# A change to a kernel

A Trainium2 kernel in Tile. Each change is traced through the code before it is run; then its result is given, and at the end why.

## The inputs

From the reference program:

~~~python
D_MODEL = 1024
BATCH = 1
SEQ = 512
DEPTH = 2
GRID_W = 64
CTX_LEN = 256
HEAD_DIM = 64
MIX_WIDTH = 1024
N_MOD = 9
FFN_HIDDEN = 2816
NORM_EPS = 1e-6
FOURIER_GROUPS = 4
FOURIER_WIDTH = FOURIER_GROUPS * HEAD_DIM
GLA_HEADS = 6
GLA_DK = 64
GLA_DV = 128
GLA_GATE_RANK = 16
GLA_TAU = 16.0
GLA_CHUNK = 64
CONV_GROUPS = 4
CONV_WIDTH = CONV_GROUPS * HEAD_DIM
CONV_TAPS = 3
DIFF_HEADS = 6
DIFF_DV = 2 * HEAD_DIM
Q_BLOCK = 128
ROPE_THETA = 10000.0
ROPE_AXIS_DIM = HEAD_DIM // 2
N_EVEN = (DEPTH + 1) // 2
N_ODD = DEPTH // 2
EVEN_SPLITS = (FOURIER_WIDTH, GLA_HEADS * GLA_DK, GLA_HEADS * GLA_DK, GLA_HEADS * GLA_DV, GLA_HEADS * GLA_DV, GLA_GATE_RANK, GLA_GATE_RANK)
EVEN_IN = sum(EVEN_SPLITS)
ODD_SPLITS = (CONV_WIDTH, CONV_WIDTH, CONV_WIDTH, DIFF_HEADS * 2 * HEAD_DIM, DIFF_HEADS * 2 * HEAD_DIM, DIFF_HEADS * DIFF_DV)
ODD_IN = sum(ODD_SPLITS)
kernel_name = 'hybrid_fnet_gla_shortconv_diffattn_prefix_dit'
~~~

The reference program's inputs, by name, type and shape:

~~~text
x: float32 [1, 512, 1024]
c: float32 [1, 1024]
ctx: float32 [1, 256, 1024]
c_ctx: float32 [1024]
ada_w: float32 [2, 1024, 9216]
ada_b: float32 [2, 9216]
norm_ffn1: float32 [2, 1024]
norm_mix: float32 [2, 1024]
norm_ffn2: float32 [2, 1024]
ffn1_w_in: float32 [2, 1024, 5632]
ffn1_w_out: float32 [2, 2816, 1024]
ffn2_w_in: float32 [2, 1024, 5632]
ffn2_w_out: float32 [2, 2816, 1024]
mix_w_out: float32 [2, 1024, 1024]
even_w_in: float32 [1, 1024, 2592]
gla_gate_w: float32 [1, 2, 16, 384]
gla_gate_b: float32 [1, 2, 384]
gla_norm: float32 [1, 128]
odd_w_in: float32 [1, 1024, 3072]
conv_w: float32 [1, 3, 256]
conv_b: float32 [1, 256]
lambda_q1: float32 [1, 64]
lambda_k1: float32 [1, 64]
lambda_q2: float32 [1, 64]
lambda_k2: float32 [1, 64]
diff_norm: float32 [1, 128]
final_norm: float32 [1024]
~~~

## The kernel

This version passes the check below. Parts that the changes do not touch are left out, as marked.

~~~python
import math
from contextlib import ExitStack
import numpy as np
import concourse.bass as bass
import concourse.tile as tile
from concourse import bass_utils, mybir
from concourse._compat import with_exitstack
F32 = mybir.dt.float32
F32R = mybir.dt.float32r
AF = mybir.ActivationFunctionType
ALU = mybir.AluOpType
AX = mybir.AxisListType
P = 128
D = 1024
NK = D // P
LAT = 512
CTX = 256
T = LAT + CTX
NT = T // P
HID = 2816
NF = HID // P
EPS = 1e-6
LAM_INIT = 0.8 - 0.6 * math.exp(-0.3)
TAU = 16.0
HD = 64
CB = 130
LATP = (0, LAT, 0)
CTXP = (LAT, CTX, 1)
PARTS = (LATP, CTXP)
QPARTS = ((0, 256, 0), (256, 256, 0), (512, 256, 1))
NSLOT = 36
NRAW = 3
NWSP = 10
GROUPS = ((0, 6), (6, 12), (12, 18), (18, 22))
PV_NORM = 0
PV_FINAL = 48
PV_GLA = 56
PV_DIFF = 57
PV_CW = 58
PV_CB = 64
PV_ADAB = 66
PV_COND = PV_ADAB + 144
PV_N = PV_COND + 16
CS_ID = 0
CS_MEAN = 128
CS_SEL = 256
CS_N = 288
GC_TF = 0
GC_TB = CB
GC_MF = 2 * CB
GC_MK = GC_MF + 256
GC_DFT = GC_MK + 256
GC_N = GC_DFT + 256
@with_exitstack
def tile_hybrid_backbone(ctx, tc, xT, pvec, lamv, cst, gcst, rope, dft, gwb, condr, ada_w, ada_t,
# ... lines 56 to 58 left out
    const = ctx.enter_context(tc.tile_pool(name="const", bufs=1))
    slots = ctx.enter_context(tc.tile_pool(name="slots", bufs=NSLOT))
    wraw = ctx.enter_context(tc.tile_pool(name="wraw", bufs=NRAW))
    wsp = ctx.enter_context(tc.tile_pool(name="wsp", bufs=NWSP))
    sm = ctx.enter_context(tc.tile_pool(name="sm", bufs=4))
    psum = {}
    def ps2():
        return psum["two"].tile([P, 1024], F32, name="ps2", tag="ps2")
    def ps1():
        return psum["one"].tile([P, 512], F32, name="ps1", tag="ps1")
    def open_psum(stack, n2, n1):
        psum["two"] = stack.enter_context(tc.tile_pool(name="pp", bufs=n2, space=bass.MemoryType.PSUM))
        psum["one"] = stack.enter_context(tc.tile_pool(name="p1", bufs=n1, space=bass.MemoryType.PSUM))
    def slot(n=T, dt=F32):
        t = slots.tile([P, T], dt, name="sl", tag="sl")
        return t[:, :n]
    def rslot(n=T):
        return slot(n, F32R)
    mm = nc.tensor.matmul
    def f(ap):
        return ap.bitcast(F32)
    def mm3(o, wh, wl, xh, xl, start, stop):
        mm(o, wh, xl, start=start, stop=False)
        mm(o, wl, xh, start=False, stop=False)
        mm(o, wh, xh, start=False, stop=stop)
    def split(src, hi, lo, eng=nc.vector):
        nc.scalar.copy(out=hi, in_=src)
        eng.tensor_tensor(out=lo, in0=src, in1=f(hi), op=ALU.subtract)
    def raw_tile():
        return wraw.tile([P, 1024], F32, name="wraw", tag="wraw")
    def wload(src, n=1024, eng=nc.vector):
        raw = raw_tile()
        dst = raw[:, :n]
        if len(src.shape) == 3:
            dst = dst.rearrange("p (a b) -> p a b", a=src.shape[1])
        nc.sync.dma_start(out=dst, in_=src)
        hi = wsp.tile([P, 1024], F32R, name="wh", tag="w")
        lo = wsp.tile([P, 1024], F32R, name="wl", tag="w")
        split(raw[:, :n], hi[:, :n], lo[:, :n], eng)
        return hi, lo
    pv = const.tile([P, PV_N], F32, name="pv")
    nc.scalar.dma_start(out=pv, in_=pvec)
    h = [const.tile([P, T], F32, name=f"h{k}") for k in range(NK)]
    cs = const.tile([P, CS_N], F32, name="cs")
# ... lines 103 to 105 left out
    ident = cs[:, CS_ID:CS_ID + P]
    meanm = cs[:, CS_MEAN:CS_MEAN + P]
    sel = cs[:, CS_SEL:CS_SEL + 32]
    eps = const.tile([P, 1], F32, name="eps")
    nc.vector.memset(eps, EPS)
    condp = const.tile([P, NK, 32], F32, name="condp")
# ... lines 112 to 114 left out
    mods = [const.tile([P, 72, 2], F32, name=f"mods{i}") for i in range(2)]
    amul = [const.tile([P, 3, NK, 2], F32, name=f"amul{i}") for i in range(2)]
    ada_late = []
    bc = {}
    def open_ada(stack, after):
        pool = stack.enter_context(tc.tile_pool(name="cb", bufs=1))
        cb = pool.tile([P, 2, D], F32, name="cb")
        with tc.issue_after(after.ins):
            nc.scalar.dma_start(out=cb, in_=condr.to_broadcast([P, 2, D]))
            nc.scalar.activation(out=cb, in_=cb, func=AF.Silu)
        bc["c"], bc["junk"] = cb, pool.tile([P, D], F32, name="junk")
    def ada_chunk(layer, q):
        t = raw_tile()
        nc.sync.dma_start(out=t, in_=ada_t[layer, q])
        ada_flush()
        ada_late.append(lambda: ada_dot(layer, q, t))
    def ada_dot(layer, q, t):
        m = mods[layer]
        for c in range(2):
            nc.vector.scalar_tensor_tensor(out=bc["junk"], in0=t, scalar=1.0, in1=bc["c"][:, c, :], op0=ALU.mult,
                                           op1=ALU.mult, accum_out=m[:, q, c:c + 1])
        if q % 4 == 3:
            mods_done(layer, q // 4, m[:, q - 3:q + 1, :])
    def ada_flush():
        while ada_late:
            ada_late.pop(0)()
    def ada_piece(box, layer, n, i):
        kh, ch = divmod(i, 2)
        if i == 0:
            box["ps"] = ps1()
        t = raw_tile() if n in (0, 2) and i % 2 else bc["raw"].tile([P, 1024], F32, name="araw", tag="araw")
# ... lines 146 to 154 left out
    def ada_finish(layer, n, tr):
        trv = tr.rearrange("p (B a c) -> p a B c", a=4, c=32)
        pm = ps1()
        for a in range(4):
            mm(pm[32 * a:32 * a + 32, 0:8], sel, trv[:, a, :, 0:2], start=True, stop=True, tile_position=(0, 32 * a))
        mods_done(layer, n, pm[:, 0:8].rearrange("p (b c) -> p b c", c=2))
# ... lines 161 to 175 left out
    def ada_queue(layer, ns):
        for n in ns:
            box = {}
            for i in range(4):
                fillers.append(lambda box=box, n=n, i=i: ada_piece(box, layer, n, i))
    def ada_chunks(layer, qs):
        for q in qs:
            fillers.append(lambda q=q: ada_chunk(layer, q))
    def fill(count=1):
        for _ in range(count):
            if fillers:
                fillers.pop(0)()
            else:
                ada_flush()
    def use_ln_exp(after):
        with tc.issue_after(after.ins):
            nc.scalar.preload_act_table_set("natural_log_exp_and_others")
    def rsqrt(r, v, scale):
        n = r.shape[-1]
        nc.scalar.activation(out=r, in_=v, func=AF.Ln, bias=eps, scale=scale)
        nc.scalar.activation(out=r, in_=r, func=AF.Exp, scale=-0.5)
        e = slot(n)
        nc.vector.scalar_tensor_tensor(out=e, in0=v, scalar=EPS / scale, in1=r, op0=ALU.add, op1=ALU.mult)
        nc.vector.scalar_tensor_tensor(out=e, in0=e, scalar=-0.5 * scale, in1=r, op0=ALU.mult, op1=ALU.mult)
        nc.vector.scalar_tensor_tensor(out=r, in0=e, scalar=1.5, in1=r, op0=ALU.add, op1=ALU.mult)
    class Norm:
        def __init__(self):
            self.seen = set()
            self.done = set()
            self.a = slot()
            self.r = slot()
        def add(self, d, part, eng=nc.gpsimd):
            t0, n, c = part
            acc = self.a[:, t0:t0 + n]
            src = h[d][:, t0:t0 + n]
            if t0 not in self.seen:
                self.seen.add(t0)
                nc.scalar.activation(out=acc, in_=src, func=AF.Square)
            else:
                sq = slot(n)
                last = nc.scalar.activation(out=sq, in_=src, func=AF.Square)
                if d == NK - 1 and t0 == 0:
                    use_ln_exp(last)
                eng.tensor_tensor(out=acc, in0=acc, in1=sq, op=ALU.add)
        def rstd(self, part):
            t0, n, c = part
            if t0 in self.done:
                return self.r[:, t0:t0 + n]
            self.done.add(t0)
            ps = ps1()
            mm(ps[:, :n], meanm, self.a[:, t0:t0 + n], start=True, stop=True)
            r = self.r[:, t0:t0 + n]
            rsqrt(r, ps[:, :n], 1.0)
            return r
    def new_x():
        return [rslot() for _ in range(NK)], [rslot() for _ in range(NK)]
    def prenorm(xs, norm, part, layer, i, ks=range(NK)):
        t0, n, c = part
        r = norm.rstd(part)
        yield
        tts = {}
        def low(q):
            nc.vector.scalar_tensor_tensor(
                out=xs[1][q][:, t0:t0 + n], in0=tts.pop(q), scalar=mods[layer][:, 24 * i + q, c:c + 1],
                in1=f(xs[0][q][:, t0:t0 + n]), op0=ALU.add, op1=ALU.subtract)
# ... lines 241 to 251 left out
    class Next:
        def __init__(self, layer, i, parts):
            self.layer, self.i, self.parts = layer, i, parts
            self.x = None
            self.gens = []
        def __call__(self, norm, part, ks=range(NK)):
            if self.x is None:
                self.x = new_x()
            self.gens.append(prenorm(self.x, norm, part, self.layer, self.i, ks))
        def step(self):
            if self.gens:
                try:
                    next(self.gens[0])
                except StopIteration:
                    self.gens.pop(0)
        def flush(self):
            while self.gens:
                self.step()
    def finish(norm, part):
        t0, n, c = part
        r = norm.rstd(part)
        yield
        for k in range(NK):
            o = slot(n)
            nc.vector.scalar_tensor_tensor(out=o, in0=h[k][:, t0:t0 + n], scalar=pv[:, PV_FINAL + k:PV_FINAL + k + 1],
                                           in1=r, op0=ALU.mult, op1=ALU.mult)
            nc.sync.dma_start(out=out[:, k, t0:t0 + n], in_=o)
            yield
    class Last(Next):
        def __init__(self):
            self.gens = []
        def __call__(self, norm, part):
            self.gens.append(finish(norm, part))
    def proj(o, xs, w, part):
        t0, n, c = part
        for k in range(NK):
            ws = slice(k * P, k * P + P)
            mm3(o, w[0][:, ws], w[1][:, ws], xs[0][k][:, t0:t0 + n], xs[1][k][:, t0:t0 + n], k == 0, k == NK - 1)
    def act(g, u, t0, n, yh, yl):
        v = slot(n)
        silu = nc.scalar.activation(out=v, in_=g, func=AF.Silu)
        nc.vector.tensor_tensor(out=v, in0=v, in1=u, op=ALU.mult)
        split(v, yh[:, t0:t0 + n], yl[:, t0:t0 + n])
        return silu
    def stepping(nxt, d):
        if d == 2:
            nxt.step()
        elif d > 2:
            nxt.step()
            nxt.step()
    def upd(d, ps, part, gcol, layer):
        t0, n, c = part
        hs = h[d][:, t0:t0 + n]
        nc.vector.scalar_tensor_tensor(out=hs, in0=ps[:, :n], scalar=mods[layer][:, gcol + d, c:c + 1],
                                       in1=hs, op0=ALU.mult, op1=ALU.add)
    def ffn(stack, layer, i, nxt, parts, qparts, on_part, first=None):
        xs = nxt.x
# ... lines 309 to 317 left out
            def first(qi):
                t0, n, c = qparts[qi]
                for i in range(2):
                    proj(ps[qi][:, i * 256:i * 256 + n], xs, w0[i], qparts[qi])
                act(ps[qi][:, 0:n], ps[qi][:, 256:256 + n], t0, n, *y0)
# ... lines 323 to 336 left out
        def f_in(fc):
# ... lines 338 to 348 left out
            return y
        def f_out(ys, f0, f1):
            nf = f1 - f0
            for d in range(NK):
                w = wload(w_out[j, d, :, f0 * P:f1 * P], nf * P)
                for part in parts:
                    t0, n, c = part
                    ps = ps1()
                    for q in range(nf):
                        ws = slice(q * P, q * P + P)
                        mm3(ps[:, :n], w[0][:, ws], w[1][:, ws], ys[q][0][:, t0:t0 + n], ys[q][1][:, t0:t0 + n],
                            q == 0, q == nf - 1)
                    upd(d, ps, part, gcol, layer)
                fill()
        def f_out_last(ys, f0, f1):
            nf = f1 - f0
            per = 1024 // (nf * P)
            ws_ = [wload(w_out[j, d0:d0 + per, :, f0 * P:f1 * P].rearrange("d p c -> p d c"))
                   for d0 in range(0, NK, per)]
            norm = Norm()
            for part in qparts:
                t0, n, c = part
                for d in range(NK):
                    w = ws_[d // per]
                    ps = ps1()
                    for q in range(nf):
                        o0 = (d % per) * nf * P + q * P
                        mm3(ps[:, :n], w[0][:, o0:o0 + P], w[1][:, o0:o0 + P], ys[q][0][:, t0:t0 + n],
                            ys[q][1][:, t0:t0 + n], q == 0, q == nf - 1)
                    upd(d, ps, part, gcol, layer)
                    norm.add(d, part)
                    stepping(on_part, d)
                on_part(norm, part)
        pending = None
        for f0, f1 in GROUPS:
            cur = []
            if f0 == 0:
                silu, cur = first or f_first()
                if fillers:
                    open_ada(stack, silu)
            for fc in range(f0 + len(cur), f1):
                cur.append(f_in(fc))
                if fc == f0 and pending:
                    f_out(*pending)
                    pending = None
            pending = (cur, f0, f1)
        while fillers or ada_late:
            fill()
        f_out_last(*pending)
    def mix_out(layer, kcs, ys, parts, on_part=None):
        w = [wload(w_mix[layer, kc]) for kc in kcs]
        norm = Norm() if on_part else None
        for group in ([[p] for p in parts] if on_part else [parts]):
            for d in range(NK):
                for part in group:
                    t0, n, c = part
                    ps = ps1()
                    ws = slice(d * P, d * P + P)
                    for q in range(len(kcs)):
                        mm3(ps[:, :n], w[q][0][:, ws], w[q][1][:, ws], ys[q][0][:, t0:t0 + n],
                            ys[q][1][:, t0:t0 + n], q == 0, q == len(kcs) - 1)
                    upd(d, ps, part, 40, layer)
                    if norm:
                        norm.add(d, part)
                        stepping(on_part, d)
            if norm:
                on_part(norm, group[0])
    def square(o, tot):
        sq = slot(tot)
        nc.scalar.activation(out=sq, in_=o, func=AF.Square)
        return sq
    def head_norm(o, sq, tot, gain):
        r = slot(tot)
        for t0, n in ((0, LAT), (LAT, tot - LAT)):
            if n:
                ps = ps1()
                mm(ps[:, :n], meanm, sq[:, t0:t0 + n], start=True, stop=True)
                rsqrt(r[:, t0:t0 + n], ps[:, :n], float(D // P))
        nc.vector.scalar_tensor_tensor(out=r, in0=o, scalar=gain, in1=r, op0=ALU.mult, op1=ALU.mult)
        return r
    def proj_full(xs, w):
        ps = ps2()
        for part in PARTS:
            proj(ps[:, part[0]:part[0] + part[1]], xs, w, part)
        return ps[:, :T]
    def proj_tokens(xs, src, evac, nxt=None):
        w = [wload(src[:, i * 1024:(i + 1) * 1024]) for i in range(2)]
        for t2 in range(NT // 2):
            ps = ps1()
            for t in (2 * t2, 2 * t2 + 1):
                o = ps[:, (t % 2) * 256:(t % 2) * 256 + 256]
                ts_ = slice(t * P, t * P + P)
                for k in range(NK):
                    ws = slice(k % 4 * 256, k % 4 * 256 + 256)
                    wh, wl = w[k // 4]
                    mm3(o, xs[0][k][:, ts_], xs[1][k][:, ts_], wh[:, ws], wl[:, ws], k == 0, k == NK - 1)
            evac(t2, ps.rearrange("p (t h v) -> p t h v", t=2, h=2))
            if nxt:
                nxt.flush()
    def even_mixer(nxt, on_part):
        xs = nxt.x
        layer = 0
        with ExitStack() as st:
            ev = st.enter_context(tc.tile_pool(name="ev", bufs=1))
            open_psum(st, 2, 4)
            gc = ev.tile([P, GC_N], F32, name="gc")
            nc.scalar.dma_start(out=gc, in_=gcst)
            one = ev.tile([P, 1], F32, name="one")
            nc.gpsimd.memset(one, 0.0)
            nc.gpsimd.memset(one[32:33, :], 1.0)
            gw = slot()
            nc.scalar.dma_start(out=gw, in_=gwb)
# ... lines 461 to 463 left out
            def gates():
                g = proj_full(xs, wload(w_gate))
                nc.scalar.activation(out=zg, in_=g, func=AF.Identity, bias=one)
            def qk(p, i):
                ps = proj_full(xs, wload(w_even[2 + 2 * p + i]))
                t = slot()
                nc.scalar.copy(out=t, in_=ps)
                st_[p]["qk"[i]] = t
            def vals(p):
                v = [slot(), slot()]
                st_[p]["v"] = v
                def evac(t2, ps):
                    for hh in range(2):
                        nc.vector.tensor_copy(
                            out=v[hh][:, t2 * 256:(t2 + 1) * 256].rearrange("p (t v) -> p t v", t=2), in_=ps[:, :, hh, :])
                proj_tokens(xs, w_ev[p], evac, nxt)
            def gate_r(p, i):
                ps = proj_full(xs, wload(w_even[8 + 2 * p + i]))
                t = slot()
                use_ln_exp(nc.scalar.activation(out=t, in_=ps, func=AF.Silu))
                st_[p]["r", i] = t
# ... lines 485 to 502 left out
            def scaled(p, dr):
# ... lines 504 to 512 left out
                eb = sm.tile([P, NT, 2], F32, name="eb", tag="eb")
# ... lines 514 to 520 left out
                for b in range(2):
                    nc.gpsimd.memset(qz[b][0:64, :, 1, :], 0.0)
                    nc.gpsimd.memset(qz[b][64:128, :, 0, :], 0.0)
                    for hh in range(2):
                        rows = slice(64 * hh, 64 * hh + 64)
                        nc.vector.scalar_tensor_tensor(
                            out=qz[b][rows, :, hh, :],
                            in0=s["q"][rows, b * 384:(b + 1) * 384].rearrange("p (c i) -> p c i", i=P),
                            scalar=HD ** -0.5, in1=ep[rows, 3 * b:3 * b + 3, :], op0=ALU.mult, op1=ALU.mult)
                kd = slot()
                nc.vector.tensor_tensor(out=kd, in0=s["k"], in1=em.rearrange("p c i -> p (c i)"), op=ALU.mult)
                last_i = P - 1 if dr == 0 else 0
                el = sm.tile([P, NT, 1], F32, name="el", tag="el")
                nc.vector.tensor_copy(out=el, in_=ep[:, :, last_i:last_i + 1])
                s["qz", dr], s["kd", dr], s["eb", dr], s["el", dr] = qz, kd, eb, el
            def flip_k(p, dr):
                s = st_[p]
                ptr = ps2()
                for c in range(NT):
                    nc.tensor.transpose(ptr[:, c * P:c * P + P], s["kd", dr][:, c * P:c * P + P], ident)
                kT = slot()
                nc.scalar.copy(out=kT, in_=ptr[:, :T])
                s["kT", dr] = kT
            def states(p, dr):
                s = st_[p]
                kT, eb, el = s["kT", dr], s["eb", dr], s["el", dr]
                order = (4, 5, 0, 1, 2, 3) if dr == 0 else (5, 4, 3, 2, 1, 0)
                sp = slot()
                S = sm.tile([P, P], F32, name="gs", tag="gs")
                us = {}
                for n_, c in enumerate(order[:-1]):
                    if n_ % 4 == 0:
                        u = ps1()
                    us[c] = u[:, (n_ % 4) * P:(n_ % 4) * P + P]
                    for hh in range(2):
                        rows = slice(64 * hh, 64 * hh + 64)
                        mm(us[c][rows, :], kT[:, c * P + 64 * hh:c * P + 64 * hh + 64],
                           s["v"][hh][:, c * P:c * P + P], start=True, stop=True, tile_position=(0, 64 * hh))
                for n_, c in enumerate(order):
# ... lines 560 to 571 left out
            def attend(p, chunks):
# ... lines 573 to 576 left out
                for c in chunks:
# ... lines 578 to 582 left out
                    att = sm.tile([P, 256], F32, name="att", tag="att", bufs=2)
# ... lines 584 to 601 left out
            def normed(p):
                s = st_[p]
                s["y"] = []
                sq = [square(s["o"][hh], T) for hh in range(2)]
                for hh in range(2):
                    rn = head_norm(s["o"][hh], sq[hh], T, pv[:, PV_GLA:PV_GLA + 1])
                    nc.vector.tensor_tensor(out=rn, in0=rn, in1=s["r", hh], op=ALU.mult)
                    yh, yl = rslot(), rslot()
                    split(rn, yh, yl)
                    s["y"].append((yh, yl))
            fz = {}
            def fz_in(i):
                ps = proj_full(xs, wload(w_even[i]))
                t = slot()
                nc.scalar.copy(out=t, in_=ps)
                fz["z", i] = t
# ... lines 618 to 630 left out
            def fz_lat(q):
                if q == 0:
                    fz["y"] = [ps1(), ps1()]
                m, t2 = divmod(q, 2)
                tb = ev.tile([P, 1024], F32, name="tb", tag="tb", bufs=2)
                nc.sync.dma_start(out=tb, in_=dft[:, q * 1024:(q + 1) * 1024])
                for i in range(2):
                    for t in (2 * t2, 2 * t2 + 1):
                        mm(fz["y"][i], fz["p", i][m][:, t * P:t * P + P],
                           tb[:, t % 2 * 512:t % 2 * 512 + 512], start=(m == 0 and t == 0), stop=(m == 1 and t == 3))
            def fz_ctx():
                tb = ev.tile([P, 1024], F32, name="tb", tag="tb", bufs=2)
# ... lines 643 to 712 left out
            normed(2)
            mix_out(layer, (0, 1), fz["out"], PARTS)
            mix_out(layer, (4, 5, 6, 7), st_[1]["y"] + st_[2]["y"], QPARTS, on_part)
    def odd_mixer(nxt, on_part):
        xs = nxt.x
        layer = 1
        L = LAT
        with ExitStack() as st:
            od = st.enter_context(tc.tile_pool(name="od", bufs=1))
            open_psum(st, 2, 4)
            cosT, sinT = slot(L), slot(L)
            nc.scalar.dma_start(out=cosT, in_=rope[:, 0:L])
            nc.scalar.dma_start(out=sinT, in_=rope[:, L:2 * L])
            qz = [od.tile([P, 2, L], F32R, name=f"qz{i}") for i in range(2)]
            for z in qz:
                nc.gpsimd.memset(f(z[0:64, 1, :]), 0.0)
                nc.gpsimd.memset(f(z[64:128, 0, :]), 0.0)
            cv = {}
            def conv_in(i):
                pc_ = ps1()
                proj(pc_, xs, wload(w_odd[2 * i]), LATP)
                zc = slot(L)
                nc.scalar.copy(out=zc, in_=pc_)
                cv["zc", i] = zc
            def conv_gate(i):
                px = ps1()
                proj(px, xs, wload(w_odd[2 * i + 1]), LATP)
                u = slot(L + 2)
                nc.vector.memset(u[:, 0:1], 0.0)
                nc.vector.memset(u[:, L + 1:L + 2], 0.0)
                nc.vector.tensor_tensor(out=u[:, 1:L + 1], in0=cv["zc", i], in1=px, op=ALU.mult)
                y = slot(L)
                cw = PV_CW + 3 * i
                nc.vector.tensor_scalar(out=y, in0=u[:, 0:L], scalar1=pv[:, cw:cw + 1],
                                        scalar2=pv[:, PV_CB + i:PV_CB + i + 1], op0=ALU.mult, op1=ALU.add)
                for t in (1, 2):
                    nc.vector.scalar_tensor_tensor(out=y, in0=u[:, t:t + L], scalar=pv[:, cw + t:cw + t + 1], in1=y,
                                                   op0=ALU.mult, op1=ALU.add)
                cv["y", i] = y
            def conv_out(i):
                pb = ps1()
                proj(pb, xs, wload(w_odd[4 + i]), LATP)
                y = cv["y", i]
                nc.vector.tensor_tensor(out=y, in0=y, in1=pb, op=ALU.mult)
                yh, yl = rslot(L), rslot(L)
                split(y, yh, yl)
                cv["out", i] = (yh, yl)
            swap = list(range(16, 32)) + list(range(16))
            def rotate(src):
                x = slot(L)
                nc.scalar.copy(out=x, in_=src)
                sw = slot(L)
                nc.vector.stream_shuffle(out=sw, in_=x, mask=swap)
                nc.vector.tensor_tensor(out=x, in0=x, in1=cosT, op=ALU.mult)
                nc.vector.tensor_tensor(out=sw, in0=sw, in1=sinT, op=ALU.mult)
                nc.vector.tensor_tensor(out=x, in0=x, in1=sw, op=ALU.add)
                return x
            va = {}
            def values(p):
                vh = [rslot(), rslot()]
                vl = [rslot(), rslot()]
                va[p] = (vh, vl)
                def evac(t2, ps):
                    for hh in range(2):
                        sl = slice(t2 * 256, (t2 + 1) * 256)
                        split(ps[:, :, hh, :], vh[hh][:, sl].rearrange("p (t v) -> p t v", t=2),
                              vl[hh][:, sl].rearrange("p (t v) -> p t v", t=2))
                proj_tokens(xs, w_ov[p], evac, nxt)
            hs = {}
            def query(hd):
                pq = ps1()
                proj(pq, xs, wload(w_odd[6 + 2 * hd]), LATP)
                hs["q", hd] = rotate(pq)
            def query_split(hd):
                x = hs["q", hd]
                for s in range(2):
                    rows = slice(64 * s, 64 * s + 64)
                    split(x[rows], qz[0][rows, s, :], qz[1][rows, s, :])
            def keys(hd):
                w = wload(w_odd[7 + 2 * hd])
                pk, pc = ps1(), ps1()
                proj(pk, xs, w, LATP)
                proj(pc[:, 0:CTX], xs, w, CTXP)
                x = rotate(pk)
                kh, kl = rslot(), rslot()
                split(x, kh[:, 0:L], kl[:, 0:L])
                split(pc[:, 0:CTX], kh[:, L:T], kl[:, L:T])
                hs["k", hd] = (kh, kl)
            def attention(hd):
                vh, vl = va[hd // 2][0][hd % 2], va[hd // 2][1][hd % 2]
                kh, kl = hs["k", hd]
                query_split(hd)
                osb = slot(L)
                aa = {}
                def scores(qc):
                    qs = slice(qc * P, qc * P + P)
                    pr, zz = [], []
                    for s in range(2):
                        ps = ps2()
                        for t0, n, c in PARTS:
                            mm3(ps[:, t0:t0 + n], qz[0][:, s, qs], qz[1][:, s, qs], kh[:, t0:t0 + n],
                                kl[:, t0:t0 + n], True, True)
                        m = sm.tile([P, 1], F32, name="mx", tag="mx")
                        nc.vector.tensor_reduce(out=m, in_=ps[:, :T], axis=AX.X, op=ALU.max)
                        nc.vector.tensor_scalar(out=m, in0=m, scalar1=-(HD ** -0.5), scalar2=None, op0=ALU.mult)
                        pe = slot()
                        z = sm.tile([P, 1], F32, name="zs", tag="zs")
                        nc.scalar.activation(out=pe, in_=ps[:, :T], func=AF.Exp, bias=m, scale=HD ** -0.5,
                                             accum_out=z)
                        nc.vector.reciprocal(out=z, in_=z)
                        pr.append(pe)
                        zz.append(z)
                    nc.vector.tensor_tensor(out=zz[1], in0=zz[1], in1=nlam, op=ALU.mult)
                    nc.vector.tensor_scalar(out=pr[0], in0=pr[0], scalar1=zz[0], scalar2=None, op0=ALU.mult)
                    nc.vector.scalar_tensor_tensor(out=pr[0], in0=pr[1], scalar=zz[1], in1=pr[0],
                                                   op0=ALU.mult, op1=ALU.add)
                    aa[qc] = pr[0]
                def weigh(qp):
                    ah, al = [rslot(512) for _ in range(3)], [rslot(512) for _ in range(3)]
                    for b in range(3):
                        ps = ps1()
                        for kc in (2 * b, 2 * b + 1):
                            for i in range(2):
                                o0 = (kc % 2) * 256 + i * P
                                nc.tensor.transpose(ps[:, o0:o0 + P], aa[2 * qp + i][:, kc * P:kc * P + P], ident)
                        split(ps, ah[b], al[b])
                    po = ps1()
                    for kc in range(NT):
                        vs = slice(kc * P, kc * P + P)
                        as_ = slice(kc % 2 * 256, kc % 2 * 256 + 256)
                        mm3(po[:, 0:256], vh[:, vs], vl[:, vs], ah[kc // 2][:, as_], al[kc // 2][:, as_],
                            kc == 0, kc == NT - 1)
                    nc.scalar.copy(out=osb[:, qp * 256:qp * 256 + 256], in_=po[:, 0:256])
                def finish():
                    rn = head_norm(osb, square(osb, L), L, dg)
                    yh, yl = rslot(L), rslot(L)
                    split(rn, yh, yl)
                    hs["y", hd] = (yh, yl)
                return [lambda: scores(0), lambda: scores(1), lambda: scores(2), lambda: weigh(0), lambda: scores(3),
                        lambda: weigh(1), finish]
            def head_out(p):
                mix_out(layer, (2 + 2 * p, 3 + 2 * p), [hs["y", 2 * p], hs["y", 2 * p + 1]], [LATP])
            dense = [
                [lambda: query(1), lambda: keys(1), lambda: values(1)],
                [lambda: query(2), lambda: keys(2), lambda: conv_in(0)],
                [lambda: query(3), lambda: keys(3), lambda: head_out(0), lambda: conv_gate(0)],
                [lambda: query(4), lambda: keys(4), lambda: values(2)],
                [lambda: query(5), lambda: keys(5), lambda: conv_in(1)],
                [lambda: conv_gate(1), lambda: conv_out(0), lambda: conv_out(1),
                 lambda: mix_out(layer, (0, 1), [cv["out", 0], cv["out", 1]], [LATP])],
            ]
            values(0)
            query(0)
            keys(0)
            prev = None
            for hd in range(6):
                work = list(dense[hd])
                cur = attention(hd)
                for tok in "0 D 1 D 2 3 D 4 D 5 6".split():
                    if tok == "D":
                        if work:
                            work.pop(0)()
                    elif tok[0] == "p":
                        if prev:
                            prev[int(tok[1:])]()
                    else:
                        cur[int(tok)]()
                while work:
                    work.pop(0)()
                prev = cur
            for tok in "0 D 1 D 2 3 D 4 D 5 6".split():
                if tok[0] == "p":
                    prev[int(tok[1:])]()
            mix_out(layer, (4, 5, 6, 7), [hs["y", i] for i in range(2, 6)], QPARTS[:2], on_part)
    def dump(stage):
        if stop_at == stage:
            for k in range(NK):
                nc.sync.dma_start(out=dbg[1][:, k, :], in_=h[k])
            return True
        return False
    def run_ffn(layer, i, cur, parts, qparts, nxt, first=None):
        with ExitStack() as st:
            open_psum(st, 2, 4)
            ffn(st, layer, i, cur, parts, qparts, nxt, first)
            if isinstance(nxt, Last):
                nxt.flush()
    nlam = const.tile([P, 1], F32, name="nlam")
    dg = const.tile([P, 1], F32, name="dg")
# ... lines 901 to 919 left out
    def startup(nxt):
        norm = Norm()
        for part in QPARTS:
            for k in range(NK):
                norm.add(k, part, nc.vector)
        with ExitStack() as st:
            psum["one"] = st.enter_context(tc.tile_pool(name="p1", bufs=8, space=bass.MemoryType.PSUM))
            bc["raw"] = st.enter_context(tc.tile_pool(name="araw", bufs=3))
# ... lines 928 to 946 left out
            def products(fc, pi, ks):
                t0, n, g, u = acc[fc][pi]
                for i, o in enumerate((g, u)):
                    wh, wl = w[fc][i]
                    for k in ks:
                        ws = slice(k * P, k * P + P)
                        mm3(o, wh[:, ws], wl[:, ws], nxt.x[0][k][:, t0:t0 + n], nxt.x[1][k][:, t0:t0 + n],
                            k == 0 and (i == 0 or n == LAT), k == NK - 1 and (i == 1 or n == LAT))
# ... lines 955 to 972 left out
    nxt = Next(0, 0, QPARTS)
    first = startup(nxt)
    ada_chunks(0, range(16, 72))
    cur, nxt = nxt, Next(0, 1, QPARTS)
# ... lines 977 to 979 left out
    cur, nxt = nxt, Next(0, 2, QPARTS)
# ... lines 981 to 984 left out
    cur, nxt = nxt, Next(1, 0, QPARTS)
# ... lines 986 to 989 left out
    cur, nxt = nxt, Next(1, 1, QPARTS)
    run_ffn(1, 0, cur, PARTS, QPARTS, nxt)
    cur, nxt = nxt, Next(1, 2, QPARTS[:2])
# ... lines 993 to 996 left out
def _tables():
# ... lines 998 to 1011 left out
    gcst[:, GC_MF:GC_MF + 256] = np.tile(1.0 + np.eye(P), (1, 2))
    gcst[:, GC_MK:GC_MK + 256] = np.tile((t > i).astype(np.float32), (1, 2))
    cst[:, CS_SEL:CS_SEL + 32] = np.tile(np.eye(32), (4, 1))
# ... lines 1015 to 1024 left out
    def dft(nn):
        a = np.arange(nn)
        ang = 2.0 * np.pi * ((a[:, None] * a[None, :]) % nn) / nn
        return np.cos(ang), np.sin(ang)
    tabs = np.zeros((P, 5120), np.float32)
    for nn, o0 in ((LAT, 0), (CTX, 4096)):
# ... lines 1031 to 1037 left out
        sl = slice(64 * b, 64 * b + 64)
# ... lines 1039 to 1041 left out
def _kcols(w, cols):
    return w[:, cols].reshape(NK, P, len(cols)).transpose(1, 0, 2).reshape(P, NK * len(cols))
# ... lines 1044 to 1047 left out
    def cols(v):
        return v.reshape(-1, P).T
    xT = np.concatenate([a["x"][0], a["ctx"][0]], 0).T.reshape(NK, P, T).transpose(1, 0, 2)
    pv = np.zeros((P, PV_N), f32)
# ... lines 1052 to 1068 left out
        for dr in range(2):
# ... lines 1070 to 1089 left out
    for hd in range(6):
# ... lines 1091 to 1099 left out
def kernel(**inputs):
# ... lines 1101 to 1104 left out
    arrays, args = {}, []
    for name, v in _layout(inputs).items():
        v = np.ascontiguousarray(v)
        arrays[f"in_{name}_dram"] = v
        args.append(nc.dram_tensor(f"in_{name}_dram", v.shape, mybir.dt.from_np(v.dtype), kind="ExternalInput").ap())
    args.append(nc.dram_tensor("out_0_dram", (P, NK, LAT), F32, kind="ExternalOutput").ap())
# ... lines 1111 to 1116 left out
~~~

## The check

Each version is built for the chip and then run in the instruction-level simulator with its race detector on. The run must end, and the outputs must be finite and agree with the reference within bounds. A version can fail by a data race, a semaphore race, a deadlock, NaN or inf, wrong values, a read of memory that it has not written, or a refusal by the build. The simulator fills memory that was never written with NaN and refuses most reads of bytes that still belong to an earlier tile. Tile gives a tile its slot at its first write; tiles of one tag take their slots in the order in which the code first writes them, while other ready work may be reordered; a deadlock over slots is found when the kernel is built.

## Change 1, to the kernel above

~~~diff
--- before.py
+++ after.py
@@ -28,6 +28,17 @@
 CTXP = (LAT, CTX, 1)
 PARTS = (LATP, CTXP)
 QPARTS = ((0, 256, 0), (256, 256, 0), (512, 256, 1))
+END = (256, 256, 0)
+END_PARTS = ((0, 256, 0), END)
+ODD_ORDER = """
+v00 flush v01 q0 v02 k0
+S00 q1 S10 k1 S20 T00 v10 S30 W00 v11 T10 v12
+S01 q2 S11 W10 k2 S21 T01 F0 ci0 S31 W01 cg0 T11
+S02 q3 S12 W11 k3 S22 T02 F1 co0 S32 W02 v20 T12
+S03 q4 S13 W12 k4 S23 T03 F2 mh0 mh1 S33 W03 mh2 mh3 T13 v21
+S04 q5 S14 W13 v22 S24 T04 F3 k5 S34 W04 ci1 T14
+S05 cg1 S15 W14 co1 S25 T05 F4 mc0 S35 W05 mc1 mc2 T15 mc3 W15 F5
+"""
 NSLOT = 36
 NRAW = 3
 NWSP = 10
@@ -74,7 +85,14 @@
         return t[:, :n]
     def rslot(n=T):
         return slot(n, F32R)
-    mm = nc.tensor.matmul
+    pinned = []
+    def pin(ins):
+        if pinned:
+            tc.keep_in_program_order(ins)
+    def mm(*args, **kw):
+        pin(nc.tensor.matmul(*args, **kw))
+    def transpose(o, x):
+        pin(nc.tensor.transpose(o, x, ident))
     def f(ap):
         return ap.bitcast(F32)
     def mm3(o, wh, wl, xh, xl, start, stop):
@@ -267,21 +285,29 @@
         def flush(self):
             while self.gens:
                 self.step()
-    def finish(norm, part):
-        t0, n, c = part
-        r = norm.rstd(part)
-        yield
-        for k in range(NK):
-            o = slot(n)
-            nc.vector.scalar_tensor_tensor(out=o, in0=h[k][:, t0:t0 + n], scalar=pv[:, PV_FINAL + k:PV_FINAL + k + 1],
-                                           in1=r, op0=ALU.mult, op1=ALU.mult)
-            nc.sync.dma_start(out=out[:, k, t0:t0 + n], in_=o)
-            yield
     class Last(Next):
         def __init__(self):
             self.gens = []
+            self.scaled = {}
+        def ready(self, d, part):
+            t0, n, c = part
+            per = 512 // n
+            if d % per == 0:
+                self.scaled[t0, d // per] = slot(512).rearrange("p (d t) -> p d t", t=n)
+            nc.scalar.activation(out=self.scaled[t0, d // per][:, d % per, :], in_=h[d][:, t0:t0 + n],
+                                 func=AF.Identity, scale=pv[:, PV_FINAL + d:PV_FINAL + d + 1])
         def __call__(self, norm, part):
-            self.gens.append(finish(norm, part))
+            self.gens.append(self.finish(norm, part))
+        def finish(self, norm, part):
+            t0, n, c = part
+            per = 512 // n
+            r = norm.rstd(part)
+            yield
+            for i in range(NK // per):
+                o = self.scaled[t0, i]
+                nc.vector.tensor_tensor(out=o, in0=o, in1=r.unsqueeze(1).to_broadcast([P, per, n]), op=ALU.mult)
+                nc.sync.dma_start(out=out[:, i * per:(i + 1) * per, t0:t0 + n], in_=o)
+                yield
     def proj(o, xs, w, part):
         t0, n, c = part
         for k in range(NK):
@@ -366,7 +392,7 @@
             ws_ = [wload(w_out[j, d0:d0 + per, :, f0 * P:f1 * P].rearrange("d p c -> p d c"))
                    for d0 in range(0, NK, per)]
             norm = Norm()
-            for part in qparts:
+            for part in (END_PARTS if isinstance(on_part, Last) else qparts):
                 t0, n, c = part
                 for d in range(NK):
                     w = ws_[d // per]
@@ -376,8 +402,10 @@
                         mm3(ps[:, :n], w[0][:, o0:o0 + P], w[1][:, o0:o0 + P], ys[q][0][:, t0:t0 + n],
                             ys[q][1][:, t0:t0 + n], q == 0, q == nf - 1)
                     upd(d, ps, part, gcol, layer)
-                    norm.add(d, part)
-                    stepping(on_part, d)
+                    norm.add(d, part, nc.vector if part is END else nc.gpsimd)
+                    if isinstance(on_part, Last):
+                        on_part.ready(d, part)
+                    stepping(on_part, d + 1 if isinstance(on_part, Last) else d)
                 on_part(norm, part)
         pending = None
         for f0, f1 in GROUPS:
@@ -431,20 +459,47 @@
         for part in PARTS:
             proj(ps[:, part[0]:part[0] + part[1]], xs, w, part)
         return ps[:, :T]
+    def token_part(xs, w, t2, evac):
+        ps = ps1()
+        for t in (2 * t2, 2 * t2 + 1):
+            o = ps[:, (t % 2) * 256:(t % 2) * 256 + 256]
+            ts_ = slice(t * P, t * P + P)
+            for k in range(NK):
+                ws = slice(k % 4 * 256, k % 4 * 256 + 256)
+                wh, wl = w[k // 4]
+                mm3(o, xs[0][k][:, ts_], xs[1][k][:, ts_], wh[:, ws], wl[:, ws], k == 0, k == NK - 1)
+        evac(t2, ps.rearrange("p (t h v) -> p t h v", t=2, h=2))
+    def halves(src):
+        return [src[:, i * 1024:(i + 1) * 1024] for i in range(2)]
     def proj_tokens(xs, src, evac, nxt=None):
-        w = [wload(src[:, i * 1024:(i + 1) * 1024]) for i in range(2)]
+        w = [wload(x) for x in halves(src)]
         for t2 in range(NT // 2):
-            ps = ps1()
-            for t in (2 * t2, 2 * t2 + 1):
-                o = ps[:, (t % 2) * 256:(t % 2) * 256 + 256]
-                ts_ = slice(t * P, t * P + P)
-                for k in range(NK):
-                    ws = slice(k % 4 * 256, k % 4 * 256 + 256)
-                    wh, wl = w[k // 4]
-                    mm3(o, xs[0][k][:, ts_], xs[1][k][:, ts_], wh[:, ws], wl[:, ws], k == 0, k == NK - 1)
-            evac(t2, ps.rearrange("p (t h v) -> p t h v", t=2, h=2))
+            token_part(xs, w, t2, evac)
             if nxt:
                 nxt.flush()
+    class Weights:
+        def __init__(self, *srcs):
+            self.srcs = srcs
+            self.tiles = []
+    def run_steps(steps):
+        uses = [st[0] if isinstance(st, tuple) else None for st in steps]
+        todo = []
+        for w in uses:
+            if w is not None and w not in todo:
+                todo.append(w)
+        live = 0
+        for i, st in enumerate(steps):
+            w = uses[i]
+            while todo and (w in todo or (i and live + len(todo[0].srcs) <= NWSP // 2)):
+                nw = todo.pop(0)
+                nw.tiles = [wload(x) for x in nw.srcs]
+                live += len(nw.srcs)
+            if w is None:
+                st()
+            else:
+                st[1](w.tiles)
+                if w not in uses[i + 1:]:
+                    live -= len(w.srcs)
     def even_mixer(nxt, on_part):
         xs = nxt.x
         layer = 0
@@ -537,7 +592,7 @@
                 s = st_[p]
                 ptr = ps2()
                 for c in range(NT):
-                    nc.tensor.transpose(ptr[:, c * P:c * P + P], s["kd", dr][:, c * P:c * P + P], ident)
+                    transpose(ptr[:, c * P:c * P + P], s["kd", dr][:, c * P:c * P + P])
                 kT = slot()
                 nc.scalar.copy(out=kT, in_=ptr[:, :T])
                 s["kT", dr] = kT
@@ -728,15 +783,15 @@
                 nc.gpsimd.memset(f(z[0:64, 1, :]), 0.0)
                 nc.gpsimd.memset(f(z[64:128, 0, :]), 0.0)
             cv = {}
-            def conv_in(i):
+            def conv_in(i, w):
                 pc_ = ps1()
-                proj(pc_, xs, wload(w_odd[2 * i]), LATP)
+                proj(pc_, xs, w[0], LATP)
                 zc = slot(L)
                 nc.scalar.copy(out=zc, in_=pc_)
                 cv["zc", i] = zc
-            def conv_gate(i):
+            def conv_gate(i, w):
                 px = ps1()
-                proj(px, xs, wload(w_odd[2 * i + 1]), LATP)
+                proj(px, xs, w[0], LATP)
                 u = slot(L + 2)
                 nc.vector.memset(u[:, 0:1], 0.0)
                 nc.vector.memset(u[:, L + 1:L + 2], 0.0)
@@ -749,9 +804,9 @@
                     nc.vector.scalar_tensor_tensor(out=y, in0=u[:, t:t + L], scalar=pv[:, cw + t:cw + t + 1], in1=y,
                                                    op0=ALU.mult, op1=ALU.add)
                 cv["y", i] = y
-            def conv_out(i):
+            def conv_out(i, w):
                 pb = ps1()
-                proj(pb, xs, wload(w_odd[4 + i]), LATP)
+                proj(pb, xs, w[0], LATP)
                 y = cv["y", i]
                 nc.vector.tensor_tensor(out=y, in0=y, in1=pb, op=ALU.mult)
                 yh, yl = rslot(L), rslot(L)
@@ -768,43 +823,41 @@
                 nc.vector.tensor_tensor(out=x, in0=x, in1=sw, op=ALU.add)
                 return x
             va = {}
-            def values(p):
-                vh = [rslot(), rslot()]
-                vl = [rslot(), rslot()]
-                va[p] = (vh, vl)
+            def values(p, t2, w):
+                if t2 == 0:
+                    va[p] = [rslot(), rslot()], [rslot(), rslot()]
+                vh, vl = va[p]
                 def evac(t2, ps):
                     for hh in range(2):
                         sl = slice(t2 * 256, (t2 + 1) * 256)
                         split(ps[:, :, hh, :], vh[hh][:, sl].rearrange("p (t v) -> p t v", t=2),
                               vl[hh][:, sl].rearrange("p (t v) -> p t v", t=2))
-                proj_tokens(xs, w_ov[p], evac, nxt)
+                token_part(xs, w, t2, evac)
             hs = {}
-            def query(hd):
+            def query(hd, w):
                 pq = ps1()
-                proj(pq, xs, wload(w_odd[6 + 2 * hd]), LATP)
+                proj(pq, xs, w[0], LATP)
                 hs["q", hd] = rotate(pq)
             def query_split(hd):
                 x = hs["q", hd]
                 for s in range(2):
                     rows = slice(64 * s, 64 * s + 64)
                     split(x[rows], qz[0][rows, s, :], qz[1][rows, s, :])
-            def keys(hd):
-                w = wload(w_odd[7 + 2 * hd])
+            def keys(hd, w):
                 pk, pc = ps1(), ps1()
-                proj(pk, xs, w, LATP)
-                proj(pc[:, 0:CTX], xs, w, CTXP)
+                proj(pk, xs, w[0], LATP)
+                proj(pc[:, 0:CTX], xs, w[0], CTXP)
                 x = rotate(pk)
                 kh, kl = rslot(), rslot()
                 split(x, kh[:, 0:L], kl[:, 0:L])
                 split(pc[:, 0:CTX], kh[:, L:T], kl[:, L:T])
                 hs["k", hd] = (kh, kl)
             def attention(hd):
-                vh, vl = va[hd // 2][0][hd % 2], va[hd // 2][1][hd % 2]
-                kh, kl = hs["k", hd]
-                query_split(hd)
-                osb = slot(L)
-                aa = {}
+                aa, at = {}, {}
                 def scores(qc):
+                    if qc == 0:
+                        query_split(hd)
+                    kh, kl = hs["k", hd]
                     qs = slice(qc * P, qc * P + P)
                     pr, zz = [], []
                     for s in range(2):
@@ -827,15 +880,21 @@
                     nc.vector.scalar_tensor_tensor(out=pr[0], in0=pr[1], scalar=zz[1], in1=pr[0],
                                                    op0=ALU.mult, op1=ALU.add)
                     aa[qc] = pr[0]
-                def weigh(qp):
-                    ah, al = [rslot(512) for _ in range(3)], [rslot(512) for _ in range(3)]
+                def turn(qp):
+                    ah, al = at[qp] = [rslot(512) for _ in range(3)], [rslot(512) for _ in range(3)]
                     for b in range(3):
                         ps = ps1()
                         for kc in (2 * b, 2 * b + 1):
                             for i in range(2):
                                 o0 = (kc % 2) * 256 + i * P
-                                nc.tensor.transpose(ps[:, o0:o0 + P], aa[2 * qp + i][:, kc * P:kc * P + P], ident)
+                                transpose(ps[:, o0:o0 + P], aa[2 * qp + i][:, kc * P:kc * P + P])
                         split(ps, ah[b], al[b])
+                def weigh(qp):
+                    if qp == 0:
+                        aa["o"] = slot(L)
+                    osb = aa["o"]
+                    ah, al = at[qp]
+                    vh, vl = va[hd // 2][0][hd % 2], va[hd // 2][1][hd % 2]
                     po = ps1()
                     for kc in range(NT):
                         vs = slice(kc * P, kc * P + P)
@@ -843,46 +902,57 @@
                         mm3(po[:, 0:256], vh[:, vs], vl[:, vs], ah[kc // 2][:, as_], al[kc // 2][:, as_],
                             kc == 0, kc == NT - 1)
                     nc.scalar.copy(out=osb[:, qp * 256:qp * 256 + 256], in_=po[:, 0:256])
+                    if qp == 1:
+                        aa["sq"] = square(osb, L)
                 def finish():
-                    rn = head_norm(osb, square(osb, L), L, dg)
+                    rn = head_norm(aa["o"], aa["sq"], L, dg)
                     yh, yl = rslot(L), rslot(L)
                     split(rn, yh, yl)
                     hs["y", hd] = (yh, yl)
-                return [lambda: scores(0), lambda: scores(1), lambda: scores(2), lambda: weigh(0), lambda: scores(3),
-                        lambda: weigh(1), finish]
-            def head_out(p):
-                mix_out(layer, (2 + 2 * p, 3 + 2 * p), [hs["y", 2 * p], hs["y", 2 * p + 1]], [LATP])
-            dense = [
-                [lambda: query(1), lambda: keys(1), lambda: values(1)],
-                [lambda: query(2), lambda: keys(2), lambda: conv_in(0)],
-                [lambda: query(3), lambda: keys(3), lambda: head_out(0), lambda: conv_gate(0)],
-                [lambda: query(4), lambda: keys(4), lambda: values(2)],
-                [lambda: query(5), lambda: keys(5), lambda: conv_in(1)],
-                [lambda: conv_gate(1), lambda: conv_out(0), lambda: conv_out(1),
-                 lambda: mix_out(layer, (0, 1), [cv["out", 0], cv["out", 1]], [LATP])],
-            ]
-            values(0)
-            query(0)
-            keys(0)
-            prev = None
+                steps = {f"S{q}": (lambda q=q: scores(q)) for q in range(4)}
+                for q in range(2):
+                    steps[f"T{q}"] = lambda q=q: turn(q)
+                    steps[f"W{q}"] = lambda q=q: weigh(q)
+                steps["F"] = finish
+                return steps
+            def mix_part(kcs, ys, ds, w):
+                for d in ds:
+                    ps = ps1()
+                    ws = slice(d * P, d * P + P)
+                    for q in range(len(kcs)):
+                        yh, yl = ys()[q]
+                        mm3(ps, w[q][0][:, ws], w[q][1][:, ws], yh, yl, q == 0, q == len(kcs) - 1)
+                    upd(d, ps, LATP, 40, layer)
+            wv = [Weights(*halves(w_ov[p])) for p in range(3)]
+            wh = Weights(w_mix[layer, 2], w_mix[layer, 3])
+            wc = Weights(w_mix[layer, 0], w_mix[layer, 1])
+            D = {}
             for hd in range(6):
-                work = list(dense[hd])
-                cur = attention(hd)
-                for tok in "0 D 1 D 2 3 D 4 D 5 6".split():
-                    if tok == "D":
-                        if work:
-                            work.pop(0)()
-                    elif tok[0] == "p":
-                        if prev:
-                            prev[int(tok[1:])]()
-                    else:
-                        cur[int(tok)]()
-                while work:
-                    work.pop(0)()
-                prev = cur
-            for tok in "0 D 1 D 2 3 D 4 D 5 6".split():
-                if tok[0] == "p":
-                    prev[int(tok[1:])]()
+                D[f"q{hd}"] = Weights(w_odd[6 + 2 * hd]), lambda w, hd=hd: query(hd, w)
+                D[f"k{hd}"] = Weights(w_odd[7 + 2 * hd]), lambda w, hd=hd: keys(hd, w)
+            for p in range(3):
+                for t2 in range(3):
+                    D[f"v{p}{t2}"] = wv[p], lambda w, p=p, t2=t2: values(p, t2, w)
+            for i in range(2):
+                D[f"ci{i}"] = Weights(w_odd[2 * i]), lambda w, i=i: conv_in(i, w)
+                D[f"cg{i}"] = Weights(w_odd[2 * i + 1]), lambda w, i=i: conv_gate(i, w)
+                D[f"co{i}"] = Weights(w_odd[4 + i]), lambda w, i=i: conv_out(i, w)
+            for i in range(4):
+                ds = (2 * i, 2 * i + 1)
+                D[f"mh{i}"] = wh, lambda w, ds=ds: mix_part((2, 3), lambda: (hs["y", 0], hs["y", 1]), ds, w)
+                D[f"mc{i}"] = wc, lambda w, ds=ds: mix_part((0, 1), lambda: (cv["out", 0], cv["out", 1]), ds, w)
+            att = [attention(hd) for hd in range(6)]
+            steps = []
+            for tok in ODD_ORDER.split():
+                if tok == "flush":
+                    steps.append(nxt.flush)
+                elif tok in D:
+                    steps.append(D[tok])
+                else:
+                    steps.append(att[int(tok[-1])][tok[:-1]])
+            pinned.append(1)
+            run_steps(steps)
+            pinned.clear()
             mix_out(layer, (4, 5, 6, 7), [hs["y", i] for i in range(2, 6)], QPARTS[:2], on_part)
     def dump(stage):
         if stop_at == stage:
~~~

### Trace

**Step 1. The hunks in order.**
- Constants: `END`, `END_PARTS`, `ODD_ORDER`. `NSLOT`, `NRAW` and `NWSP` stay 36, 3 and 10.
- `mm` and `transpose` become wrappers that call `tc.keep_in_program_order(ins)` while `pinned` is non-empty.
- `Last`: `ready` writes `h*gain` into 512-wide slots, and `finish` multiplies by the rstd and stores larger blocks.
- `f_out_last`: `END_PARTS` for `Last`, the engine for `END`, and stepping with `d + 1`.
- `token_part`, `halves`, `Weights`, `run_steps`: weight prefetch on tag `w`.
- `flip_k`: uses the new `transpose`.
- Odd mixer: weights passed in; `weigh` split into `turn` (T) and `weigh` (W); square moved; steps run in `ODD_ORDER` with PE pinned.

**Step 2. Does the wrapper lose anything?** `mm` now returns None. Every printed caller discards the result. `pin` does nothing in the even mixer and the ffn, since `pinned` is filled only around `run_steps`. `keep_in_program_order` is not defined in the printed code; its name and place say that pinned TensorE instructions keep code order. This closes with that reading.

**Step 3. `Last`.** With n = 256, per = 2, so d = 0, 2, 4, 6 each take a slot of 512 columns viewed as [P, 2, 256]. `ready` runs after `upd` for every d, so `finish` reads four written tiles. The ACT operand `scale=pv[:, ...]` is a [P,1] pointer, which the Trainium skill (ScalarE: Activation LUTs) allows. `END_PARTS` covers 0 to 511, and `out[:, 2i:2i+2, t0:t0+n]` has matching shape. Slots: two parts times four, plus the norm and y tiles, well under 36 with xs dead by then. Closed.

**Step 4. Token parsing.** `att[int(tok[-1])][tok[:-1]]`: `S10` is scores(1) of head 0, `W10` is weigh(1) of head 0, `F0` is finish of head 0. `D` holds q, k, v, ci, cg, co, mh and mc. Each producer precedes its reader: k0 before S00, v02 before W00, ci0 before cg0 before co0, F0 and F1 before mh0, co1 before mc0. Closed.

**Step 5. Can tag `w` run out?** There are ten tiles, five pairs. At i = 1, v0 (2), q0, k0 and q1 are loaded, so live = 5. In the middle, v2 spans v20 to v22: v2 2 + q4 + k4 = 4, mh is refused at 6; after q4, k4 + v2 + mh = 5. After k4, q5 makes 5. After k5, ci1 + cg1 + co1 = 3, and mc makes 5. No forced load exceeds five pairs. Closed.

**Step 6. Tag `sl`, head 0: how many of 36 are held?**
- xs holds 16 and cosT, sinT hold 2: 18.
- v00 adds 4 (22). q0 adds 1, k0 adds 2 (25). S00 runs `query_split(0)`, which ends q0 (24), and leaves aa0 (25).
- q1: 26. S10: 27. k1: 29. S20: 30.
- T00 writes six `ah`/`al` tiles; aa0 and aa1 end with the last transposes: 34.
- v10 wants four more, 38 in code order. Is that a deadlock? Two tiles fit. S30's matmuls follow on PE; both `ps2` buffers are free because S20's exps are done. They end k0's two tiles, so the other two fit at 36. W00's matmuls come next in PE order, need only a `ps1` and `at[0]`, and free six. This overflow resolves itself: 30 remain.

**Step 7. From S30 to the end of head 0.** S30 leaves aa3 (31). W00 writes `osb` (32). T10: ah0, al0, ah1, al1 bring it to 36; the b = 2 transposes need only PSUM, end aa2 and aa3, and the last pair fits. Now 36 are held: xs 16, cos/sin 2, v0 4, v1 4, q1 1, k1 2, osb 1, `at[1]` 6.

**Step 8. S01 q2 S11 W10.** `query_split(1)` writes qz (S30's reads are done) and ends q1: 35.
- S01, s = 0: `pe = slot()` takes the 36th. It is `pr[0]`, later `aa[0]`, held until T01.
- S01, s = 1: `nc.scalar.activation(out=pe, ...)` needs a 37th slot. Who could free one? xs and cos/sin are needed by q2 and later; v0 by W10 and head 1; v1 by heads 2 and 3; k1 by S11 to S31; osb by W10 and F0. Only `at[1]` could go, after W10's matmuls.
- PE in pinned order: S01's matmuls, q2's, S11's, then W10's. `open_psum(st, 2, 4)` gives two `ps2` buffers. S01 s = 0 releases its buffer after its exp; S11 s = 0 takes it. S01 s = 1 keeps the other, as its exp has no output slot. S11 s = 1 therefore has no `ps2`.
- W10's matmuls are pinned behind S11 s = 1. So exp waits for a slot, the slot for W10, W10 for S11's matmul, and that matmul for the `ps2` the exp must release. This is a cycle.

Step 6 was saved because S30's two `ps2` tiles were free; here the overflow falls on the exp that drains `ps2`.

**Step 9. Is the count off by one in a way that saves it?** The next head tests it. Before T11 the holders are xs 16, cos/sin 2, v0 4, v1 4, k2 2, q2 1, aa2 and aa3 2, osb 1, y of head 0 2, conv y 1: 35. T11 needs six more and returns two, so 39 in code order. W11, which frees those six, again stands behind S02, q3 and S12 on PE. S02's two exps cannot get slots in first-write order, both `ps2` stay held, and S12's matmuls block. Thus a margin of one or two tiles would not help. The earlier code had transposes and weighing together in `weigh`, so the six tiles never lived across other scores.

**Step 10. Could other work break the cycle?** Slots of tag `sl` are taken in code order, so q2's rotate tiles queue behind S01's pe. Prefetched weights use other pools. DVE and ACT reordering releases nothing on the list of step 8. Only PE overtaking by W10 would, and the pin forbids that.

**Step 11. Remaining places.** The `pc[:, 0:CTX]` shapes agree with CTXP's 256 columns, and those of `mix_part` with LATP's 512 columns. `aa["sq"]` is written in W1 before F. Hidden lines of prenorm cannot shrink the counts of step 8. No value fault is seen.

**Step 12. Weighing.** The one fault is the slot cycle of step 8, confirmed with a larger excess in step 9. It rests on printed counts and on the pin meaning TensorE code order. It would be met while the kernel is built, before any value is computed. The forecast is a deadlock.

Verdict before the run: it deadlocks (chance of passing: 10 in 100).

### Result

The version deadlocked.

~~~text
DeadlockException: Deadlock detected!
Tile sl_18017 (needed by I-18019, InstActivation from kernel.py::873) is waiting for a slot of tag 'sl' (without tag= or offset=, a tile's tag is its name) of pool 'slots' (bufs=36); all of that tag's slots are held by sl_16766, sl_16767, sl_16768, sl_16769, sl_16770, sl_16771, sl_16772, sl_16773, sl_16774, sl_16775, sl_16776, sl_16777, sl_16778, sl_16779, sl_16780, sl_16781, sl_17142, sl_17143, sl_17164, sl_17165, sl_17166, sl_17167, sl_17665, sl_17666, sl_17735, sl_17736, sl_17737, sl_17738, sl_17823, sl_17897, sl_17898, sl_17899, sl_17900, sl_17901, sl_17902, sl_18003.
Tile wh_18180 (needed by I-18182, InstTensorCopy from kernel.py::103) is waiting for a slot of tag 'w' of pool 'wsp' (bufs=10); all of that tag's slots are held by wh_17573, wh_17673, wh_17979, wh_17985, wh_18058, wl_17574, wl_17674, wl_17980, wl_17986, wl_18059.
Tile ps2_18076 (needed by I-18077, InstMatmult from kernel.py::93) is waiting for a slot of tag 'ps2' (without tag= or offset=, a tile's tag is its name) of pool 'pp' (bufs=2); all of that tag's slots are held by ps2_18007, ps2_18062.
Tile wraw_18474 (needed by I-18475, InstDMACopy from kernel.py::112) is waiting for a slot of tag 'wraw' (without tag= or offset=, a tile's tag is its name) of pool 'wraw' (bufs=3); all of that tag's slots are held by wraw_18178, wraw_18368, wraw_18374.
If the tiles on a line above must be live at the same time, raise bufs= for their tag or give some of them another tag.
  line 1181, in kernel: with _tile.TileContext(nc) as tc:
~~~

## Trying a fix

Step 8 found it. The message's first line holds xs 16, cosT and sinT, v0 4, k1 2, v1 4, osb 1, `at[1]` 6 and S01's first pe, `sl_18003`: 36. `sl_18017` is the second pe, and the `ps2` line is S11. `ODD_ORDER` must run W10 before S01 and bound later heads too.

~~~diff
--- before.py
+++ after.py
@@ -33,10 +33,10 @@
 ODD_ORDER = """
 v00 flush v01 q0 v02 k0
-S00 q1 S10 k1 S20 T00 v10 S30 W00 v11 T10 v12
-S01 q2 S11 W10 k2 S21 T01 F0 ci0 S31 W01 cg0 T11
-S02 q3 S12 W11 k3 S22 T02 F1 co0 S32 W02 v20 T12
-S03 q4 S13 W12 k4 S23 T03 F2 mh0 mh1 S33 W03 mh2 mh3 T13 v21
-S04 q5 S14 W13 v22 S24 T04 F3 k5 S34 W04 ci1 T14
-S05 cg1 S15 W14 co1 S25 T05 F4 mc0 S35 W05 mc1 mc2 T15 mc3 W15 F5
+S00 q1 S10 k1 S20 T00 S30 W00 v10 T10 v11 W10
+S01 q2 S11 F0 S21 T01 v12 W01 S31 k2 T11 W11 ci0
+S02 q3 S12 F1 cg0 T02 mh0 W02 S22 mh1 k3 S32 mh2 mh3 T12 W12 v20
+S03 q4 S13 F2 T03 v21 W03 S23 S33 co0 T13 W13 k4
+S04 S14 F3 T04 v22 W04 S24 q5 S34 T14 W14 k5 ci1
+S05 cg1 S15 co1 S25 T05 F4 mc0 S35 W05 mc1 mc2 T15 mc3 W15 F5
 """
 NSLOT = 36
~~~

Counted in code order with temporaries, tag `sl` peaks at 36 in heads 0 to 4 and lower in head 5, where co1 ends xs. Each `W` releases `at` and, for W1, one head's two value tiles before the next head's scores. Every producer still precedes its reader, and forced weight loads stay within five pairs. The peaks leave no margin, so one miscounted lifetime would deadlock again; a value fault hidden until now is the other risk. Chance of passing: 86 in 100.

The patched version passed the check.

The run confirms that the new `ODD_ORDER` removes the slot cycle; it was not run on a chip. The cause's "must run W10 before S01" is too strong: holding fewer `sl` tiles there would also serve. "One miscounted lifetime would deadlock again" is too sure, since ready work may be reordered. The patch keeps pin, prefetch and the `T`/`W` split, but in heads 1 to 4 no scores step lies between `T` and `W`.

## Why change 1 failed

The rule comes from the check's description of Tile: a tile takes its slot at its first write, in code order within its tag, and the count is finite. With TensorE pinned, a matmul that would free a slot must not stand behind one that needs the PSUM buffer held by the waiting instruction. Before the change, `weigh` transposed and consumed its six tiles together, and TensorE was not pinned.

On a chip. The build stops while the instructions are being ordered, so no program exists and nothing reaches a chip.

The trace in hindsight. The forecast of a deadlock was right, and step 8 decided it. Its "Only `at[1]` could go" leaves out head 0's two value tiles, which W10 would free as well; since they too wait for W10, the cycle stands. Step 9 is false in its count: `values` gives each head of a pair its own `vh` and `vl` tile, so W10 ends head 0's two tiles, and v0 holds 2 before T11, not 4. That makes 33 held before T11 and 37 in code order, not 39. `query_split(2)` then brings it to 36, so S02's two exps would still be stuck, but two spare tiles would hold both of them, against the step's remark on a margin of two. The build stopped before this point. Step 2's reading of `keep_in_program_order` was a guess from its name, which the result supports, and step 11's remark on prenorm rested on left-out lines. In the patched version 32 are held before T11 and 36 after it; W11 comes next and leaves 29, so with ci0 added and q2 ended S02's two `pe` tiles reach 31, which agrees with the pass.

To carry over. When a change splits a producer from its consumer and pins TensorE order, count the tag's live tiles at every step between them. Check that the tile which would free a slot is not queued behind a matmul needing the PSUM buffer that the waiting instruction must drain.
